# A change to a kernel

A Trainium2 kernel in Tile. Each change is traced through the code before it is run; then its result is given, and at the end why.

## The inputs

From the reference program:

~~~python
D_MODEL = 1024
BATCH = 1
SEQ = 512
DEPTH = 1
N_META = 16
CHUNK = 64
N_PAD = CHUNK - N_META
GLA_HEADS = 4
GLA_DK = 128
GLA_DV = 256
GLA_KEY = GLA_HEADS * GLA_DK
GLA_VAL = GLA_HEADS * GLA_DV
GATE_RANK = 16
GATE_TAU = 16.0
SSM_WIDTH = D_MODEL
SSM_GROUP = 16
SSM_GROUPS = SSM_WIDTH // SSM_GROUP
SSM_STATE = 64
D_FF = 4 * D_MODEL
EPS = 1e-6
Q_END = GLA_KEY
K_END = Q_END + GLA_KEY
V_END = K_END + GLA_VAL
R_END = V_END + GLA_VAL
A_END = R_END + GATE_RANK
U_END = A_END + SSM_WIDTH
G1_END = U_END + D_MODEL
IN_WIDTH = G1_END + D_MODEL
kernel_name = "hybrid_gla_s5_gated_block"
~~~

The reference program's inputs, by name, type and shape:

~~~text
x: float32 [1, 512, 1024]
meta_tokens: float32 [16, 1024]
g_mix_pre: float32 [1, 1024]
w_in: float32 [1, 1024, 6160]
w_gate_up: float32 [1, 16, 512]
b_gate: float32 [1, 512]
gla_norm_g: float32 [1, 4, 256]
w_o_gla: float32 [1, 1024, 1024]
a_re: float32 [1, 64, 64]
a_im: float32 [1, 64, 64]
log_step: float32 [1, 64]
b_re: float32 [1, 64, 64, 16]
b_im: float32 [1, 64, 64, 16]
c_re: float32 [1, 64, 16, 64]
c_im: float32 [1, 64, 16, 64]
d_skip: float32 [1, 1024]
w_glu: float32 [1, 1024, 2048]
b_glu: float32 [1, 2048]
w_out: float32 [1, 1024, 1024]
g_mix_post: float32 [1, 1024]
g_ffn_pre: float32 [1, 1024]
w_ff1: float32 [1, 1024, 4096]
w_ff2: float32 [1, 4096, 1024]
g_ffn_post: float32 [1, 1024]
~~~

## The kernel

This version passes the check below. Parts that the changes do not touch are left out, as marked.

~~~python
from contextlib import ExitStack
from itertools import zip_longest
import concourse.bass as bass
import concourse.tile as tile
from concourse import mybir
from concourse._compat import with_exitstack
from concourse.masks import make_identity
F32 = mybir.dt.float32
F32R = mybir.dt.float32r
I32 = mybir.dt.int32
AF = mybir.ActivationFunctionType
ALU = mybir.AluOpType
PSUM = bass.MemoryType.PSUM
DRAM = bass.MemoryType.DRAM
P = 128
D = 1024
KT = D // P
SEQ = 512
NM = 16
NT = NM + SEQ
HALVES = ((0, 256), (256, NT))
TT = SEQ // P
HEADS = 4
# ... lines 24 to 29 left out
LEAD = 32
TAIL = 56
TAU = 16.0
CH = 64
T8 = 8
NCK = NT // T8
NST = NCK - 1
# ... lines 37 to 41 left out
C_Q, C_K, C_V, C_R, C_A, C_U, C_ZG, C_ZS = 0, 512, 1024, 2048, 3072, 3088, 4112, 5136
@with_exitstack
def hybrid_block(ctx: ExitStack, tc: tile.TileContext, io, out: bass.AP):
    nc = tc.nc
    V, S, G = nc.vector, nc.scalar, nc.gpsimd
    pinned = [False]
    class PE:
        @staticmethod
        def matmul(*args, **kw):
            ins = nc.tensor.matmul(*args, **kw)
            return tc.keep_in_program_order(ins) if pinned[0] else ins
# ... lines 53 to 63 left out
    def mk(pool, shape, dt=F32, tag=None, **kw):
        count[0] += 1
        name = f"{tag or 'x'}_{count[0]}"
        size = 1
        for n in shape[1:]:
            size *= n
        if pool not in lined or size % LINE == 0:
            return pool.tile(shape, dt, tag=tag or name, name=name, **kw)
        t = pool.tile([shape[0], -(-size // LINE) * LINE], dt, tag=tag or name, name=name, **kw)[:, :size]
        if len(shape) == 2:
            return t
        dims = " ".join("abcd"[: len(shape) - 1])
        return t.rearrange(f"p ({dims}) -> p {dims}", **dict(zip("abcd", shape[1:])))
    def f32(t):
        return t.bitcast(F32)
    def pool(name, bufs=1, space=None, stack=None, side="left", padded=False):
        kw = {"side": side} if space is None else {"space": space}
        if space != DRAM:
            kw["reuse_waits"] = "tile"
        made = (stack or ctx).enter_context(tc.tile_pool(name=name, bufs=bufs, **kw))
        if padded:
            lined.append(made)
        return made
    cst = pool("cst", padded=True)
    wp = pool("wp", padded=True)
    dr = pool("dr", space=DRAM)
    ps_mm = pool("ps_mm", bufs=4, space=PSUM)
    ps_sm = pool("ps_sm", bufs=4, space=PSUM)
    cst.tile([P, LEAD], F32, tag="lead", name="lead")
    pool("top", side="right").tile([P, TAIL], F32, tag="tail", name="tail")
    warm = mk(cst, [P, 1], tag="warm")
    V.memset(warm, 1.0)
    epst = mk(cst, [P, 1], tag="epst")
    V.memset(epst, EPS)
    ident = mk(cst, [P, P], tag="ident")
    make_identity(nc, ident)
# ... lines 100 to 107 stand in the diff
        n = ssum.shape[0]
        parts = mk(pl, [n, 4], tag=tag + "_r", bufs=2)
        a, hm, b, hb = (parts[:, i : i + 1] for i in range(4))
        bias, half = epst[:n], -0.5 * EPS
        if more is not None:
            V.tensor_scalar(b, more, 1.0 / D, EPS, op0=ALU.mult, op1=ALU.add)
            V.tensor_scalar(hb, more, -0.5 / D, -0.5 * EPS, op0=ALU.mult, op1=ALU.add)
            bias, half = b, hb
        S.activation(a, ssum, AF.Sqrt, scale=1.0 / D, bias=bias)
        V.tensor_scalar(hm, ssum, -0.5 / D, half, op0=ALU.mult, op1=ALU.add)
        V.reciprocal(y, a)
        V.scalar_tensor_tensor(a, y, hm, y, op0=ALU.mult, op1=ALU.mult)
        return V.scalar_tensor_tensor(y, a, 1.5, y, op0=ALU.add, op1=ALU.mult)
    def rsqrt(y, ms, pl, tag):
        shape = [ms.shape[0], *ms.shape[1:]]
        V.tensor_scalar(y.bitcast(I32), ms.bitcast(I32), -0.5, -550020641.0, op0=ALU.mult, op1=ALU.add)
        a = mk(pl, shape, tag=f"{tag}_a")
        for i in range(3):
            V.tensor_mul(a, y, y)
            V.scalar_tensor_tensor(a, a, 0.5, ms, op0=ALU.mult, op1=ALU.mult)
            V.scalar_tensor_tensor(y, a, -1.5, y, op0=ALU.add, op1=ALU.mult)
    def split_hi(dst, src, scale=1.0):
        S.activation(dst, src, AF.Copy, scale=scale)
    def raw_w(src):
        kt, n = src.shape[0] // P, src.shape[1]
        raw = mk(wp, [P, kt, P], tag="wraw", bufs=3)
        return nc.sync.dma_start(raw[:, :, :n], src.rearrange("(k p) n -> p k n", p=P)), raw
    def split_w_hi(raw):
        hi = mk(wp, [P, raw.shape[1], P], F32R, tag="whi", bufs=3)
        split_hi(hi, raw)
        return hi
    def split_w_lo(raw, hi):
        lo = mk(wp, [P, raw.shape[1], P], F32R, tag="wlo", bufs=3)
        V.tensor_sub(lo, raw, f32(hi))
        return lo
    def split_w(raw):
        hi = split_w_hi(raw)
        return hi, split_w_lo(raw, hi)
    def load_w(src):
        return [split_w(raw_w(src[:, c : c + P])[1]) for c in range(0, src.shape[1], P)]
    def mm3(ps, whi, wlo, xhi, xlo, kt, within=None):
        for k in range(kt):
            if within and k == within[0]:
                within[1]()
            PE.matmul(ps, whi(k), xhi(k), start=(k == 0), stop=False)
            PE.matmul(ps, whi(k), xlo(k), start=False, stop=False)
            last = PE.matmul(ps, wlo(k), xhi(k), start=False, stop=(k == kt - 1))
        return last
    def feat_tile(w, xh, xl, c0, c1, ps, m=P, kt=KT, within=None):
        hi, lo = w
        return mm3(ps, lambda k: hi[:, k, :m], lambda k: lo[:, k, :m], lambda k: xh[:, k, c0:c1], lambda k: xl[:, k, c0:c1], kt, within)
    def turned_tokens(src, n, q, tag):
        pv = bank(tag).rearrange("p (k t) -> p k t", k=4)
        for k in range(4):
            PE.transpose(pv[:, k, :n], src[:, (4 * q + k) * P : (4 * q + k + 1) * P], ident[:n, :n])
        return pv[:, :, :n]
    def transpose_tokens(src, n, hi, lo, col, tag="mm"):
        for q in range(2):
            pv = turned_tokens(src, n, q, tag)
            dst = slice(4 * q, 4 * q + 4)
            split_hi(hi[:, dst, col : col + n], pv)
            V.tensor_sub(lo[:, dst, col : col + n], pv, f32(hi)[:, dst, col : col + n])
    def cmul(pl, orr, oi, ar, ai, br, bi, shape, tag, eng=V, bufs=1):
        ta = mk(pl, shape, tag=tag + "a", bufs=bufs)
        tb = mk(pl, shape, tag=tag + "b", bufs=bufs)
# ... lines 173 to 175 left out
        ta = mk(pl, shape, tag=tag + "a", bufs=bufs)
        tb = mk(pl, shape, tag=tag + "b", bufs=bufs)
# ... lines 178 to 180 left out
    def erot(E, n, m, pl):
# ... lines 182 to 184 left out
        ta = mk(pl, bc, tag="mta")
        tb = mk(pl, bc, tag="epb")
# ... lines 187 to 190 left out
    skept = ExitStack()
    pq = pool("pq", stack=skept, side="right")
    s5 = ExitStack()
    p5 = pool("p5", stack=s5, side="right")
    st5 = ExitStack()
    qc = pool("qc", stack=st5, side="right")
    s1 = ExitStack()
    px = pool("px", stack=s1, padded=True)
    pinned[0] = True
    xh, xl = (mk(px, [P, KT, LINE + SEQ], F32R, tag=t)[:, :, :NT] for t in ("xh", "xl"))
    w_in = io["w_in"][0]
    sg = ExitStack()
    pg = pool("pg", stack=sg)
    ud = mk(dr, [NBLK, GB, HG, T8, NCK], tag="ud")
    scale_rows = []
    def u_took(ps, ut, q, raw=False):
        a = HALVES[q][0]
        src = ps.rearrange("p (c s) -> p s c", s=T8)
        first, n = NM // T8, 32
        parts = [(first + a // T8, 0, n)]
        if q:
            parts.append((0, n, first))
        for to, c, n in parts:
            dst, got = ut[:, :, to : to + n], src[:, :, c : c + n]
            if raw:
                V.tensor_mul(dst, got, scale_rows[0][:, :, to : to + n])
            else:
                S.copy(dst, got)
    def u_half(w, ut, q):
        a, b = HALVES[q]
        ps = bank("mm")
# ... lines 222 to 226 left out
        return mk(pg, shape, tag="ut", bufs=3)
# ... lines 228 to 237 left out
    N = 64
    ab = mk(qc, [P, 3, N], tag="ab")
    tri = mk(pg, [P, TT, P], I32, tag="tri")
    def scratch():
        return mk(pg, [P, TT, P], tag="sc0", bufs=1)
    trif = scratch()
    G.memset(trif, 1.0)
    G.affine_select(out=trif, in_=trif, pattern=[[0, TT], [1, P]], compare_op=ALU.is_ge, fill=0.0, base=0, channel_multiplier=-1)
# ... lines 246 to 249 left out
    class Noted:
        def __init__(self):
            self.ops = []
        def __getattr__(self, name):
            return lambda *args, **kw: self.ops.append(lambda: getattr(V, name)(*args, **kw))
    def sc2(o, i, a, b, op0, op1):
        N_.tensor_scalar(o, i, a, b, op0=op0, op1=op1)
    def fma(o, i, a, c):
        N_.scalar_tensor_tensor(o, i, a, c, op0=ALU.mult, op1=ALU.add)
    def vexp(x, n, tag):
# ... lines 260 to 263 left out
        sc2(k, x, 1.4426950408889634, MAGIC, ALU.mult, ALU.add)
        sc2(k, k, MAGIC, None, ALU.subtract, ALU.bypass)
# ... lines 266 to 268 left out
        for c in (1.3981999507e-3, 8.3334519073e-3, 4.1665795894e-2, 1.6666665459e-1, 5.0000001201e-1):
            N_.scalar_tensor_tensor(e, e, c, r, op0=ALU.add, op1=ALU.mult)
        N_.scalar_tensor_tensor(e, e, 1.0, r, op0=ALU.add, op1=ALU.mult)
        sc2(e, e, 1.0, None, ALU.add, ALU.bypass)
        sc2(k.bitcast(I32), k, 127.0, 8388608.0, ALU.add, ALU.mult)
# ... lines 274 to 282 left out
    th, mag, j, r, r2, sn, cs, t1, t2, t3, ct, sn2, zr, den = (mk(qc, [P, N], tag=t) for t in ("th", "mag", "j", "r", "r2", "sn", "cs", "t1", "t2", "t3", "ct", "sn2", "zr", "den"))
    def denominator():
        N_.tensor_mul(den, are, are)
        N_.tensor_mul(t3, aim, aim)
        N_.tensor_add(den, den, t3)
        N_.reciprocal(den, den)
    def angle():
        sc2(j, th, 0.6366197723675814, MAGIC, ALU.mult, ALU.add)
        sc2(j, j, MAGIC, None, ALU.subtract, ALU.bypass)
# ... lines 292 to 295 left out
    def sine():
        sc2(sn, r2, -1.9515295891e-4, 8.3321608736e-3, ALU.mult, ALU.add)
        N_.tensor_mul(sn, sn, r2)
        N_.scalar_tensor_tensor(sn, sn, -1.6666654611e-1, r2, op0=ALU.add, op1=ALU.mult)
        N_.scalar_tensor_tensor(sn, sn, 1.0, r, op0=ALU.add, op1=ALU.mult)
    def cosine():
        sc2(cs, r2, 2.443315711809948e-5, -1.388731625493765e-3, ALU.mult, ALU.add)
        N_.tensor_mul(cs, cs, r2)
        N_.scalar_tensor_tensor(cs, cs, 4.166664568298827e-2, r2, op0=ALU.add, op1=ALU.mult)
        N_.scalar_tensor_tensor(cs, cs, -0.5, r2, op0=ALU.add, op1=ALU.mult)
        sc2(cs, cs, 1.0, None, ALU.add, ALU.bypass)
    def quadrant():
        sc2(t1, j, 0.25, MAGIC, ALU.mult, ALU.add)
        sc2(t1, t1, MAGIC, None, ALU.subtract, ALU.bypass)
        fma(j, t1, -4.0, j)
        N_.scalar_tensor_tensor(t1, j, -1.0, j, op0=ALU.mult, op1=ALU.max)
        sc2(t2, t1, -1.0, 2.0, ALU.mult, ALU.add)
        N_.tensor_mul(j, j, t2)
        sc2(t1, t1, -1.0, 1.0, ALU.mult, ALU.add)
    def turned_():
        N_.tensor_mul(ct, cs, t1)
        N_.tensor_mul(t2, sn, j)
        N_.tensor_mul(sn2, sn, t1)
        N_.tensor_mul(t3, cs, j)
        N_.tensor_sub(ct, ct, t2)
        N_.tensor_add(sn2, sn2, t3)
    def ratio():
# ... lines 323 to 325 left out
        sc2(zr, lr, -1.0, None, ALU.add, ALU.bypass)
        N_.tensor_mul(t2, li, aim)
        N_.tensor_mul(t1, zr, are)
        N_.tensor_mul(r, li, are)
        N_.tensor_mul(t3, zr, aim)
        N_.tensor_add(t1, t1, t2)
        N_.tensor_sub(r, r, t3)
        N_.tensor_mul(nat[:, FR, :], t1, den)
        N_.tensor_mul(nat[:, FI, :], r, den)
    def eighth():
        for i in range(3):
            N_.tensor_mul(t1, ct, ct)
            N_.tensor_mul(t2, sn2, sn2)
            N_.scalar_tensor_tensor(sn2, ct, 2.0, sn2, op0=ALU.mult, op1=ALU.mult)
            N_.tensor_sub(ct, t1, t2)
            N_.tensor_mul(mag, mag, mag)
        N_.tensor_mul(t1, ct, ct)
        N_.tensor_mul(t2, sn2, sn2)
        N_.tensor_add(t1, t1, t2)
        sc2(t1, t1, -0.5, 1.5, ALU.mult, ALU.add)
        N_.tensor_mul(nat[:, E8R, :], ct, t1)
        N_.tensor_mul(nat[:, E8I, :], sn2, t1)
# ... lines 348 to 361 left out
    sx = ExitStack()
    pxt = pool("pxt", stack=sx, padded=True)
# ... lines 364 to 366 left out
    nc.scalar.dma_start(g8, io["g_cols"])
    xT = mk(pxt, [P, KT, NT], tag="xT")
    rh, rl = (mk(pxt, [P, KT, LINE + SEQ], F32R, tag=t)[:, :, :NT] for t in ("rh", "rl"))
    raws, xts, loaded = [mk(wp, [P, KT, P], tag="wraw", bufs=3) for _ in range(2)], {}, None
    def behind():
        return tc.issue_after(loaded.ins) if loaded else ExitStack()
    def first_w(queue, i, k, n):
        return queue.dma_start(raws[i][:, k : k + n], w_in[k * P : (k + n) * P, C_U + i * P : C_U + (i + 1) * P].rearrange("(k p) n -> p k n", p=P))
# ... lines 375 to 378 left out
    for i, k, n in (("x", 0, 1), ("x", 1, 1), (0, 2, 2), ("x", 2, 2), (1, 2, 2), ("x", 4, 2), (0, 4, 4), (1, 4, 4), ("x", 6, 2)):
        with behind():
            if i == "x":
                loaded = nc.sync.dma_start(xT[:, k : k + n, :256], io["x_cols0"][:, k : k + n])
            else:
                loaded = first_w(nc.sync, i, k, n)
    idle = bank()
    def busy(n, cols=256):
        for _ in range(n):
            PE.matmul(idle[:, :cols], ones[:, :P], ones[:, :cols], start=True, stop=True)
    def x_load(t):
        n = NM if t == TT else P
        xt = mk(pxt, [P, D], tag="xt", bufs=5)
        xts[t] = xt, n
        return nc.sync.dma_start(xt[:n], io["meta_tokens"] if t == TT else io["x"][0, t * P : (t + 1) * P, :])
    early = []
    for kind, i in (("h", 0), ("h", 4), ("a", 0), ("u", 2), ("x", 0), ("x", 1), ("x", 2), ("x", 3), ("x", 4), ("u", 3), ("u", 4), ("w", 0), ("g", 0), ("u", 5), ("c", 0), ("u", 6), ("u", 7)):
        with behind():
            if kind == "x":
                loaded = x_load(i)
            elif kind == "h":
                loaded = nc.sync.dma_start(xT[:, i : i + 4, 256:], io["x_cols1"][:, i : i + 4])
            elif kind == "a":
                loaded = nc.sync.dma_start(ab, io["a_step"])
            elif kind == "w":
                wraw = mk(pg, [P, KT, 16], tag="waraw")
                loaded = nc.sync.dma_start(wraw, w_in[:, C_A : C_A + 16].rearrange("(k p) n -> p k n", p=P))
            elif kind == "g":
                wgu = scratch()[:96].rearrange("p a b -> p (a b)")
                loaded = nc.sync.dma_start(wgu, io["w_gates"])
# ... lines 409 to 411 left out
            else:
                loaded, raw = raw_w(w_in[:, C_U + i * P : C_U + (i + 1) * P])
# ... lines 414 to 417 left out
    rs = mk(pxt, [P, TT + 1], tag="xrs")
    rows = mk(pxt, [P, NT], tag="xrows")
    scale_rows.append(mk(pxt, [P, T8, NCK], tag="xrowp"))
    V, S = InOrder(nc.vector), InOrder(nc.scalar)
# ... lines 422 to 428 left out
    def squared(i):
        xt, n = xts[i]
# ... lines 431 to 435 left out
        S.activation(a, ms, AF.Sqrt, scale=1.0 / D, bias=epst)
# ... lines 437 to 440 left out
        V.scalar_tensor_tensor(y, a, 1.5, y, op0=ALU.add, op1=ALU.mult)
# ... lines 442 to 448 left out
    def rows_of(q, ps):
        a, b = HALVES[q]
        S.copy(rows[:, a:b], ps[:, : b - a])
        src = ps.rearrange("p (c s) -> p s c", s=T8)
# ... lines 453 to 463 left out
    def low(q, ks):
        cols = slice(*HALVES[q])
        for k in ks:
            kk = slice(k, k + 2)
            V.tensor_sub(xl[:, kk, cols], xT[:, kk, cols], f32(xh)[:, kk, cols])
    def raw_product(w, q, ps, within=None):
# ... lines 470 to 482 left out
    w0, w1 = (tuple(mk(wp, [P, KT, P], F32R, tag=t, bufs=3) for t in ("whi", "wlo")) for _ in range(2))
    for k in range(KT):
        taken_raw(k, 0)
        for w, raw in zip((w0, w1), raws):
# ... lines 487 to 590 left out
        S.activation(ga, ga, AF.Exp, scale=-1.0)
        S.activation(ga, ga, AF.Ln, bias=1.0)
# ... lines 593 to 601 left out
    AHEAD = 2
# ... lines 603 to 605 left out
    def early_slot(before, after):
        n = at[0]
        at[0] += 1
        raw = raws[7] if n == 0 else raw_w(dense[n + AHEAD][0])[1]
        hi = split_w_hi(raw)
        for go in (before, after):
# ... lines 612 to 615 left out
            if hi is not None:
                ready[n + AHEAD] = hi, split_w_lo(raw, hi)
                hi = None
# ... lines 619 to 639 left out
    def gate_slot(c0, m, dst, tile_of=None):
# ... lines 641 to 651 left out
        return mk(pg, [P, NT], tag="ut", bufs=3)[:, :SEQ]
# ... lines 653 to 688 left out
        for dst, src in ((Lr, lam[:, 0]), (Li, lam[:, 1])):
# ... lines 690 to 704 left out
        S.activation(CA, CA, AF.Copy, scale=sgn)
# ... lines 706 to 741 left out
    sums = [(1.45, lambda h=h: decay_sums(h)) for h in range(HEADS)]
    for i, (n, c) in enumerate(((1, 1.2), (2, 1.4), (4, 2.4))):
        jobs.append(sums[i])
        jobs.append((c, lambda n=n: chunk_powers(n)))
# ... lines 746 to 775 left out
    class Head:
# ... lines 777 to 861 left out
        def scores(self):
# ... lines 863 to 865 left out
            pv = ps.rearrange("p (t c) -> p t c", t=TT)
            for t in range(TT):
                a, b = t * P, t * P + CH
                PE.matmul(pv[:CH, t, :CH], kin[:, a:b], qin[:, a:b], start=True, stop=True)
                PE.matmul(pv[:CH, t, CH:], kx[:, t, :], qx[:, t, :], start=True, stop=True)
                PE.matmul(pv[CH:, t, CH:], kin[:, b : b + CH], qin[:, b : b + CH], start=True, stop=True)
            V.copy_predicated(sc[:CH], tri[:CH], pv[:CH])
            V.copy_predicated(sc[CH:, :, CH:], tri[CH:, :, CH:], pv[CH:, :, CH:])
        def states(self):
            self.st = []
            for t in range(0, TT, 2):
                pst = bank().rearrange("p (t v) -> p t v", t=2)
                for i in range(t, t + 2):
                    k, v = (self.ktok[:, i - 1, :], self.vtok[:, i - 1, :]) if i else (self.kmeta, self.vmeta)
                    PE.matmul(pst[:, i % 2], k, v, start=True, stop=True)
                for i in range(t, t + 2):
# ... lines 882 to 884 left out
                    else:
                        self.held = V.scalar_tensor_tensor(st, self.st[-1], self.dec[:, i - 1 : i], pst[:, i % 2], op0=ALU.mult, op1=ALU.add)
                    self.st.append(st)
        def outputs(self):
            sc = scb[0]
            oss = mk(pgb, [P, TT], tag="oss", bufs=2)
            ops = [bank().rearrange("p (t v) -> p t v", t=2) for _ in range(2)]
            for t in range(TT):
                po = ops[t // 2][:, t % 2]
                PE.matmul(po, sc[:, t, :], self.vtok[:, t, :], start=True, stop=False)
                PE.matmul(po, self.qg[:, t * P : (t + 1) * P], self.st[t], start=False, stop=True)
            for t in range(TT):
                osq = mk(pgb, [P, DV], tag="osq", bufs=1)
                S.activation(osq, ops[t // 2][:, t % 2], AF.Square, accum_out=oss[:, t : t + 1])
            V.tensor_scalar(oss, oss, 1.0 / DV, EPS, op0=ALU.mult, op1=ALU.add)
            ors = mk(pgb, [P, TT], tag="ors", bufs=2)
            rsqrt(ors, oss, pgb, "orr")
            self.on = mk(pgb, [P, TT, DV], tag="on")
            for t in range(TT):
                S.activation(self.on[:, t], ops[t // 2][:, t % 2], AF.Copy, scale=ors[:, t : t + 1])
        def turn_outputs(self):
            for v in range(2):
                m = 2 * self.h + v
                ps = bank()
                for t in range(TT):
                    PE.transpose(ps[:, t * P : (t + 1) * P], self.on[:, t, v * P : (v + 1) * P], ident)
                oT = mk(pgb, [P, SEQ], tag="oT", bufs=2)
                S.activation(oT, ps, AF.Copy, scale=vecs[:, V_GN + m : V_GN + m + 1])
                nc.gpsimd.dma_start(og_dram[m], oT)
    class Block:
        def __init__(self, blk):
            self.blk = blk
            self.gs = slice(blk * GB, (blk + 1) * GB)
# ... lines 918 to 922 left out
        def tables(self):
# ... lines 924 to 927 left out
            S.copy(self.M2[:, :, 0], CA[:, self.gs])
# ... lines 929 to 931 left out
            for g0 in (0, 4):
                gg = slice(g0, g0 + 4)
# ... lines 934 to 936 left out
                yield
            V.tensor_mul(M1, B, lr)
            yield
# ... lines 940 to 942 left out
            yield
        def turns(self):
            S.copy(d0[:, :, 1:], prm[:, M8 - FR, self.gs].unsqueeze(2).to_broadcast([P, GB, NST - 1]))
            self.E = mk(b5, [P, 2, GB, NST], tag="E")
            S.copy(self.E[:, :, :, :9], E8[:, :, self.gs, :])
# ... lines 948 to 950 left out
            for n in (8, 16, 32):
                yield
                erot(self.E, n, n, b5)
        def kernels(self):
            ps = bank()
            for j in range(GB // 2):
                for e in range(2):
                    g = 2 * j + e
                    PE.matmul(ps[32 * j : 32 * j + 32, e * P : (e + 1) * P], BA[:, self.blk * GB + 2 * j : self.blk * GB + 2 * j + 2, :].rearrange("p g h -> p (g h)"), self.M2[:, g, 0:8, :].rearrange("p l h -> p (l h)"), start=True, stop=True)
            krow = mk(b5, [P, P], tag="krow", bufs=1)
            S.copy(krow, ps[:, :P])
            V.copy_predicated(krow, odd, ps[:, P : 2 * P])
            V.scalar_tensor_tensor(krow[:, :HG], i16, vecs[:, V_D + self.blk : V_D + self.blk + 1], krow[:, :HG], op0=ALU.mult, op1=ALU.add)
            nc.gpsimd.dma_start(kpad[self.gs].rearrange("g h l -> (g h) l")[:, 112:], krow)
        def scan(self):
# ... lines 966 to 971 left out
            def exchanged(src, gg):
                S.copy(vs[:64, gg], src[64:])
                S.copy(vs[64:, gg], src[:64])
            for g0 in range(0, GB, 4):
                ps = bank()
                pv = ps[:, : 4 * NST].rearrange("p (g c) -> p g c", g=4)
                for g in range(4):
                    PE.matmul(pv[:, g], self.M1[:, g0 + g].rearrange("p c n -> p (c n)"), U[:, g0 + g, :NST], start=True, stop=True)
                gg = slice(g0, g0 + 4)
                V.tensor_mul(v[:, gg], pv, E[:, 0, gg])
                exchanged(pv, gg)
# ... lines 983 to 985 left out
            V.tensor_tensor_scan(flat, d0.rearrange("p g c -> p (g c)"), flat, 0.0, op0=ALU.mult, op1=ALU.add)
            yield
            X = self.X = mk(b5, [P, GB, NST], tag="X", bufs=1)
            exchanged(v, slice(0, GB))
# ... lines 990 to 992 left out
        def output(self):
            y = bank()
            yv = y.rearrange("p (j n) -> p j n", j=4)
            for j in range(4):
                for part in range(2):
                    for e in range(2):
                        g = 4 * e + j
                        if part:
# ... lines 1001 to 1003 left out
                        PE.matmul(yv[64 * e : 64 * e + 64, j], a, b, start=(part == 0), stop=(part == 1))
            q = mk(pq, [P, SEQ], tag="q", bufs=1)
            S.activation(q, y, AF.Square, scale=0.044715**0.5)
            V.scalar_tensor_tensor(q, q, 1.0, y, op0=ALU.add, op1=ALU.mult)
            S.activation(q, q, AF.Sigmoid, scale=1.5957691216057308)
            self.q = mk(pq, [P, T8, 4, HG], tag="qt", bufs=1)
            V.tensor_mul(self.q.rearrange("p t j h -> p j t h"), q.rearrange("p (j t h) -> p j t h", j=4, t=T8), yv.rearrange("p j (t h) -> p j t h", t=T8))
        def turn_output(self, last=False):
            ps = bank()
            for i in range(4):
                PE.transpose(ps[:, i * P : (i + 1) * P], self.q[:, 2 * i : 2 * i + 2].rearrange("p t j h -> p (t j h)"), ident)
            if last:
                self.qT = mk(pq, [P, SEQ], tag="qT", bufs=1)
                pv = ps.rearrange("p (i e c) -> p e i c", e=2, c=CH)
                for t in range(2):
                    for e in range(2):
                        dst = self.qT[64 * e : 64 * e + 64].rearrange("p (i t c) -> p t i c", t=2, c=CH)[:, t]
                        (S.copy if t == e else V.tensor_copy)(dst, pv[64 * t : 64 * t + 64, e])
                return
            qT = mk(pq, [P, 4, 2, CH], tag="qT", bufs=1)
            S.copy(qT.rearrange("p i e c -> p (i e c)"), ps)
            for t in range(2):
                for e in range(2):
                    dst = qd[self.blk][64 * e : 64 * e + 64].rearrange("p (i t c) -> p t i c", t=2, c=CH)[:, t]
                    nc.gpsimd.dma_start(dst, qT[64 * t : 64 * t + 64, :, e])
    def r_slot(m):
        def go(w):
            ps = bank("mm")
# ... lines 1032 to 1034 left out
            sg_ = mk(po_, [P, SEQ], tag="rs", bufs=2)
# ... lines 1036 to 1038 left out
            split_hi(ogh[:, m], sg_)
            V.tensor_sub(ogl[:, m], sg_, f32(ogh)[:, m])
        dense.append((cols("w_in", C_R + m * P), go))
    def o_slot(m):
        def go(w):
            ps = bank("mm")
# ... lines 1045 to 1052 left out
        dense.append((cols("w_o_gla", m * P), go))
    heads, blocks = [], [Block(b) for b in range(NBLK)]
    for h in range(HEADS):
        heads.append(Head(h))
# ... lines 1057 to 1068 left out
    first = blocks[0].tables()
    jobs.extend((c, lambda: next(first, None)) for c in (2.6, 1.4, 1.2, 2.6))
    early_slot(2.2, 2.2)
    early_slot(2.2, 100.0)
    assert not jobs and next(first, None) is None
    sga.close()
    sgb = ExitStack()
    pgb = pool("pgb", stack=sgb)
    NS = 80
    metas = [mk(pgb, [NS, DV + P], F32R, tag=f"meta{i}") for i in range(2)]
    for t in metas:
        S.copy(t, scb[0][:NS].rearrange("p a b -> p (a b)")[:, : DV + P])
# ... lines 1081 to 1110 left out
    V, S = nc.vector, nc.scalar
    for b, blk in enumerate(blocks):
# ... lines 1113 to 1147 left out
            last.turn_outputs()
        if b == HEADS:
            sgb.close()
            sg.close()
            so = ExitStack()
            po_ = pool("po", stack=so, padded=True)
            ogh = mk(po_, [P, KT, SEQ], F32R, tag="ogh")
            ogl = mk(po_, [P, KT, SEQ], F32R, tag="ogl")
        next(following, None)
        if b < NBLK - 1:
            slot()
        if this:
            this.scores()
            this.states()
        blocks[b - 1].turn_output()
        next(following, None)
    slot()
    blocks[-1].output()
    slot()
    blocks[-1].turn_output(last=True)
    while at[0] < len(dense):
        slot()
    so.close()
# ... lines 1171 to 1180 stand in the diff
    gl = mk(pgl, [P, KT, SEQ], F32R, tag="gl")
    for m in range(KT):
        if m == NBLK - 1:
            q = blocks[m].qT
        else:
            q = mk(pgl, [P, SEQ], tag="qi", bufs=4)
# ... lines 1187 to 1194 stand in the diff
            ps = bank("mm")
            feat_tile(w, gh, gl, 0, SEQ, ps)
            s_ = mk(pgl, [P, SEQ], tag="ms", bufs=2)
            S.activation(s_, ps, AF.Sigmoid, bias=vecs[:, V_BGLU + 8 + m : V_BGLU + 9 + m])
            zt = mk(pgl, [P, SEQ], tag="zi", bufs=2)
# ... lines 1200 to 1205 stand in the diff
            feat_tile(w, gh, gl, 0, SEQ, ps)
            t = mk(pgl, [P, SEQ], tag="ti", bufs=2)
# ... lines 1208 to 1234 stand in the diff
        return rs
    sf = ExitStack()
    pf = pool("pf", stack=sf, side="right", padded=True)
    hh = mk(pf, [P, KT, SEQ], F32R, tag="hh")
# ... lines 1239 to 1303 stand in the diff
        fv = f[:, 4 * jj : 4 * jj + 4].rearrange("p (j k) t -> p k j t", k=2)
        return fv[:, 0, :, :HT], fv[:, 1, :, :HT], fv[:, 0, :, HT:], fv[:, 1, :, HT:]
    def early_sums(jj):
        a11, a12, a21, a22 = quarters(jj)
        V.tensor_add(s1[:, 2 * jj : 2 * jj + 2], a21, a22)
        V.tensor_sub(a21, a11, a21)
    spw = ExitStack()
    pw2 = pool("pw2", stack=spw)
    def weight_sums(j):
        raw = mk(pw2, [P, 2, D], tag="w2raw", bufs=2)
        nc.gpsimd.dma_start(raw, w2[2 * j * P : (2 * j + 2) * P, :].rearrange("(k p) n -> p k n", p=P))
        t_ = mk(pw2, [P, 4, 512], tag="w2t", bufs=2)
        V.tensor_sub(t_[:, 0], raw[:, 0, 512:], raw[:, 0, :512])
        V.tensor_sub(t_[:, 1], raw[:, 1, 512:], t_[:, 0])
        V.tensor_sub(t_[:, 2], raw[:, 1, 512:], raw[:, 0, 512:])
        V.tensor_sub(t_[:, 3], raw[:, 1, :512], t_[:, 1])
        nc.gpsimd.dma_start(td2[:, j].rearrange("i p n -> p i n"), t_)
    def relu2(m, ps):
        r_ = mk(pff, [P, SEQ], tag="relu", bufs=2)
        S.activation(r_, ps, AF.Relu)
        return V.tensor_mul(f[:, m], r_, r_)
    for w, ps in zip(ws, pss):
        feat_tile(w, hh, hl, 256, 512, ps[:, 256:])
    pinned[0] = False
    for m, ps in enumerate(pss):
        relu2(m, ps)
    j = 0
    for m in range(EARLY, MF):
        ps = bank("mm")
        feat_tile(load_w(w1[:, m * P : (m + 1) * P])[0], hh, hl, 0, SEQ, ps)
        squared = relu2(m, ps)
        if m % 4 == 3:
            early_sums(m // 4)
        while j < NJ and EARLY + j * (MF - EARLY) // NJ <= m:
            with tc.issue_after(squared.ins):
                weight_sums(j)
            j += 1
    spw.close()
    sf.close()
    po_ = pool("pout", side="right", padded=True)
    gff = mk(po_, [P, D], tag="gff")
    hts = [mk(po_, [P, D], tag=f"h{t}") for t in range(TT)]
    cs_ = [mk(po_, [P, D], tag=f"c{t}") for t in range(TT)]
    p5 = [mk(po_, [P, 512], tag=f"p5{t}") for t in range(2)]
    X, Y, Z = ([bank(tag) for _ in range(2)] for tag in ("sm", "sm", "mm"))
    later = []
    def operands(a, b, jj):
        raw = mk(wp, [P, 2, 512], tag="wraw", bufs=3)
        nc.sync.dma_start(raw, b)
        bh, bl = (mk(wp, [P, 2, 512], F32R, tag=t, bufs=3) for t in ("whi", "wlo"))
        halved = S.activation(bh, raw, AF.Copy)
        if later and jj % 2:
            with tc.issue_after(halved.ins):
                nc.scalar.dma_start(*later.pop(0))
        V.tensor_sub(bl, raw, f32(bh))
        ah, al = (mk(pff, [P, 2, HT], F32R, tag=t, bufs=3) for t in ("fh", "fl"))
        split_hi(ah, a)
        V.tensor_sub(al, a, f32(ah))
        return ah, al, bh, bl
    def step(acc, t, ops, first, last):
        ah, al, bh, bl = ops
        ts_ = slice(t * P, (t + 1) * P)
        for q in range(2):
            for i, (a, b) in enumerate(((ah, bh), (ah, bl), (al, bh))):
                PE.matmul(acc[t], a[:, q, ts_], b[:, q, :], start=first and q == 0 and i == 0, stop=last and q == 1 and i == 2, skip_group_check=True)
    def b_of(k, n):
        return lambda jj: w2.rearrange("(j k p) n -> k p j n", k=2, p=P)[k, :, 2 * jj : 2 * jj + 2, n * 512 : (n + 1) * 512]
    def t_of(i):
        return lambda jj: td2[i - 1, 2 * jj : 2 * jj + 2].rearrange("j p n -> p j n")
    def a_of(i):
        return lambda jj: quarters(jj)[i]
    def s1_of(jj):
        return s1[:, 2 * jj : 2 * jj + 2]
    def product(acc, a, b, first, beside=None, last=False, closes=False):
        held = []
        for jj in range(NJ // 2):
            ops = operands(a(jj), b(jj), jj)
            if beside:
                beside(jj)
            if last and jj >= NJ // 2 - 2:
                held.append(ops)
                continue
            for t in range(2):
                step(acc, t, ops, first and jj == 0, jj == NJ // 2 - 1)
        return held
    def take(dst, acc):
        for t in range(2):
            S.copy(dst[t], acc[t])
    def to_s2(jj):
        a11 = quarters(jj)[0]
        V.tensor_sub(a11, s1_of(jj), a11)
    def to_s4(jj):
        a11, a12 = quarters(jj)[:2]
        V.tensor_sub(a12, a12, a11)
    left, right = slice(0, 512), slice(512, D)
    sm = [mk(po_, [P, 2], tag=f"ffacc{t}") for t in range(TT)]
    def half(t, n, src):
        ns = slice(n * 512, (n + 1) * 512)
        squares(po_, sm[t], 1 - n, src)
        V.tensor_mul(cs_[t][:, ns], src, gff[:, ns])
    def store(t):
        rs = row_scale(po_, sm[t], "ff")
        for n in range(2):
            ns = slice(n * 512, (n + 1) * 512)
            V.scalar_tensor_tensor(cs_[t][:, ns], cs_[t][:, ns], rs, hts[t][:, ns], op0=ALU.mult, op1=ALU.add)
            for i, queue in enumerate((nc.sync, nc.scalar if t == 3 else nc.gpsimd)):
                queue.dma_start(out[0].rearrange("(c t) d -> t c d", t=T8)[2 * t + i, :, ns], cs_[t][i * CH : (i + 1) * CH, ns])
# ... lines 1411 to 1413 left out
    later.append((gff, io["g_ffn_post"][0].partition_broadcast(P)))
    later.extend((hts[t], h_dram[t]) for t in range(TT))
    product(Y, s1_of, t_of(1), True, to_s2)
    take(p5, Y)
    product(X, a_of(0), t_of(2), False)
    take([c[:, right] for c in cs_[:2]], X)
    product(Z, a_of(1), b_of(1, 0), True, closes=True)
    for t in range(2):
        V.tensor_add(cs_[t][:, left], cs_[t][:, left], Z[t])
    product(X, a_of(2), t_of(3), False, to_s4)
    take([c[:, right] for c in cs_[2:]], X)
    for t in range(2):
        V.tensor_add(cs_[2 + t][:, right], cs_[2 + t][:, right], p5[t])
        half(2 + t, 1, cs_[2 + t][:, right])
        half(t, 0, cs_[t][:, left])
    product(Y, a_of(1), b_of(1, 1), False, closes=True)
    for t in range(2):
        V.tensor_add(cs_[t][:, right], cs_[t][:, right], Y[t])
        half(t, 1, cs_[t][:, right])
        store(t)
    held = product(X, a_of(3), t_of(4), False, last=True)
    for t in range(2):
        for i, ops in enumerate(held):
            step(X, t, ops, False, i == len(held) - 1)
        half(2 + t, 0, X[t])
        store(2 + t)
def laid_out(np, given):
# ... lines 1441 to 1447 stand in the diff
    ct = [m.transpose(2, 0, 1).reshape(64, 1024) for m in (cr, ci)]
    for name, (one, two) in (("b_cols", bt), ("c_cols", ct)):
        rows[name] = np.stack([np.concatenate([one, two]), np.concatenate([two, one])])
    tokens = np.concatenate([a["x"][0], a["meta_tokens"]]).T.reshape(8, P, NT).transpose(1, 0, 2)
    rows["x_cols0"], rows["x_cols1"] = tokens[:, :, :256], tokens[:, :, 256:]
# ... lines 1453 to 1461 stand in the diff
    import numpy as np
    import concourse.bacc as bacc
    from concourse.bass_utils import run_bass_kernel_spmd
    nc = bacc.Bacc("TRN2", target_bir_lowering=False, num_devices=1)
    arrays, io = {}, {}
    for name, a in laid_out(np, inputs).items():
        a = np.ascontiguousarray(a)
        arrays[f"in_{name}_dram"] = a
        io[name] = nc.dram_tensor(f"in_{name}_dram", a.shape, mybir.dt.from_np(a.dtype), kind="ExternalInput").ap()
    shape, dtype = _OUTS[0]
    res = nc.dram_tensor("out_0_dram", shape, mybir.dt.from_np(np.dtype(dtype)), kind="ExternalOutput").ap()
    with tile.TileContext(nc) as tc:
        hybrid_block(tc, io, res)
    r = run_bass_kernel_spmd(nc, [arrays], core_ids=[0])
    return r.results[0]["out_0_dram"]
~~~

## The check

Each version is built for the chip and then run in the instruction-level simulator with its race detector on. The run must end, and the outputs must be finite and agree with the reference within bounds. A version can fail by a data race, a semaphore race, a deadlock, NaN or inf, wrong values, a read of memory that it has not written, or a refusal by the build. The simulator fills memory that was never written with NaN and refuses most reads of bytes that still belong to an earlier tile. Tile gives a tile its slot at its first write; tiles of one tag take their slots in the order in which the code first writes them, while other ready work may be reordered; a deadlock over slots is found when the kernel is built. The race detector takes semaphore waits and drains, with what follows from them, as order. Queue order serves between TensorE's matmuls and transposes, except in the row-tile case below; on another engine it does not order a compute instruction's write after an earlier compute instruction's read, whatever the distance. It also counts as data races, when nothing orders them, two engines on one PSUM bank and 32-partition quadrant, reads included; two matmuls from different row tiles of one tiling mode into one bank and quadrant; and two Pool instructions in which different Q7 cores both read or both write the same 16 partitions, the cores being counted from each operand's start partition. A wait on an engine's compute instruction covers its earlier compute instructions. Most reads of SBUF or PSUM bytes last written under another tensor's name are refused, padding included.

## Change 1, to the kernel above

~~~diff
--- before.py
+++ after.py
@@ -100,8 +100,8 @@
     sgn = mk(cst, [P, 1], tag="sgn")
     G.memset(sgn[:64], 1.0)
     G.memset(sgn[64:], -1.0)
-    vecs = mk(cst, [P, 36], tag="vecs")
-    V_GN, V_BGLU, V_BGATE, V_D = 0, 8, 24, 28
+    vecs = mk(cst, [P, 44], tag="vecs")
+    V_GN, V_BGLU, V_BGATE, V_D, V_GF = 0, 8, 24, 28, 36
     def bank(tag="sm"):
         return mk(ps_mm if tag == "mm" else ps_sm, [P, 512], tag=tag)
     def root(y, ssum, pl, tag, more=None):
@@ -1171,10 +1171,22 @@
     sb5.close()
     s5.close()
     s1.close()
+    HT = SEQ // 2
+    A11, A12, A22, S2, S3, S4, S1 = range(7)
+    ORDER = (A11, A12, S1, S2, S4, S3, A22)
     sw = ExitStack()
     pw = pool("pw", stack=sw, padded=True)
-    mh = mk(pw, [P, KT, SEQ], F32R, tag="mh")
-    ml = mk(pw, [P, KT, SEQ], F32R, tag="ml")
+    ah, al = {}, {}
+    for i in ORDER:
+        for side in (ah, al):
+            side[i] = mk(pw, [P, 4, HT], F32R, tag="aq", bufs=14)
+    def b_slot():
+        return [mk(pw, [P, 4, 512], F32R, tag=t, bufs=3) for t in ("bh", "bl")]
+    b1, b2_, b5_ = (b_slot() for _ in range(3))
+    w_out = io["w_out"][0]
+    tdo = mk(dr, [3, 4, P, 512], tag="tdo")
+    swo = ExitStack()
+    pwo = pool("pwo", stack=swo, padded=True)
     sgl = ExitStack()
     pgl = pool("pgl", stack=sgl, side="right", padded=True)
     gh = mk(pgl, [P, KT, SEQ], F32R, tag="gh")
@@ -1187,8 +1199,38 @@
             nc.gpsimd.dma_start(q, qd[m])
         split_hi(gh[:, m], q)
         V.tensor_sub(gl[:, m], q, f32(gh)[:, m])
+    def split_to(hi, lo, src):
+        split_hi(hi, src)
+        V.tensor_sub(lo, src, f32(hi))
+    def out_weights(j):
+        raw = mk(pwo, [P, 2, D], tag="woraw", bufs=1)
+        nc.gpsimd.dma_start(raw, w_out[2 * j * P : (2 * j + 2) * P, :].rearrange("(k p) n -> p k n", p=P))
+        w11, w12, w21, w22 = (raw[:, k, n : n + 512] for k in range(2) for n in (0, 512))
+        t1, t2, t3, t4 = (mk(pgl, [P, SEQ], tag="qi", bufs=4) for _ in range(4))
+        V.tensor_sub(t1, w12, w11)
+        V.tensor_sub(t2, w22, t1)
+        V.tensor_sub(t3, w22, w12)
+        V.tensor_sub(t4, w21, t2)
+        for (hi, lo), src in ((b1, w11), (b2_, w21), (b5_, t1)):
+            split_to(hi[:, j], lo[:, j], src)
+        for i, t in enumerate((t2, t3, t4)):
+            nc.gpsimd.dma_start(tdo[i, j], t)
+    def mixed(c, i, src):
+        m = src.rearrange("p (h t) -> p h t", h=2)
+        if i == 0:
+            split_to(ah[A11][:, c], al[A11][:, c], m[:, 0])
+            return
+        e, o = mixed.even, m
+        split_to(ah[A12][:, c], al[A12][:, c], o[:, 0])
+        split_to(ah[A22][:, c], al[A22][:, c], o[:, 1])
+        V.tensor_add(o[:, 1], e[:, 1], o[:, 1])
+        V.tensor_sub(e[:, 1], e[:, 0], e[:, 1])
+        V.tensor_sub(e[:, 0], o[:, 1], e[:, 0])
+        V.tensor_sub(o[:, 0], o[:, 0], e[:, 0])
+        for n, part in ((S1, o[:, 1]), (S2, e[:, 0]), (S4, o[:, 0]), (S3, e[:, 1])):
+            split_to(ah[n][:, c], al[n][:, c], part)
     wg = io["w_glu"][0]
-    for c in range(0, D, 256):
+    for c4, c in enumerate(range(0, D, 256)):
         ss_ = []
         for i, w in enumerate(load_w(wg[:, D + c : D + c + 256])):
             m = c // P + i
@@ -1200,6 +1242,8 @@
             nc.sync.dma_start(zt, zs[m])
             V.tensor_mul(s_, s_, zt)
             ss_.append(s_)
+        if c4 == 3:
+            out_weights(3)
         for i, w in enumerate(load_w(wg[:, c : c + 256])):
             m = c // P + i
             ps = bank("mm")
@@ -1208,27 +1252,19 @@
             nc.sync.dma_start(t, td[m])
             V.scalar_tensor_tensor(ss_[i], ps, vecs[:, V_BGLU + m : V_BGLU + m + 1], ss_[i], op0=ALU.add, op1=ALU.mult)
             V.tensor_add(ss_[i], ss_[i], t)
-            split_hi(mh[:, m], ss_[i])
-            V.tensor_sub(ml[:, m], ss_[i], f32(mh)[:, m])
+            mixed.even = ss_[0].rearrange("p (h t) -> p h t", h=2)
+            mixed(c4, i, ss_[i])
+        if c4 < 3:
+            out_weights(c4)
     sgl.close()
+    swo.close()
     skept.close()
     h_dram = mk(dr, [TT, P, D], tag="hd")
-    gpost = mk(pw, [P, D], tag="gpost")
-    gffn = mk(pw, [P, D], tag="gffn")
-    nc.scalar.dma_start(gpost, io["g_mix_post"][0].partition_broadcast(P))
-    nc.scalar.dma_start(gffn, io["g_ffn_pre"][0].partition_broadcast(P))
-    woh = mk(pw, [P, KT, D], F32R, tag="woh")
-    wol = mk(pw, [P, KT, D], F32R, tag="wol")
-    for k in range(KT):
-        raw = mk(wp, [P, D], tag="wraw", bufs=3)
-        nc.sync.dma_start(raw, io["w_out"][0][k * P : (k + 1) * P, :])
-        split_hi(woh[:, k], raw)
-        V.tensor_sub(wol[:, k], raw, f32(woh)[:, k])
     def squares(pl, acc, i, src):
         junk = mk(pl, [P, 512], tag="junk", bufs=2)
         S.activation(junk, src, AF.Square, accum_out=acc[:, i : i + 1])
-    def sums(pl, tag):
-        return mk(pl, [P, 2], tag=tag + "acc", bufs=2)
+    def sums(pl, tag, bufs=2):
+        return mk(pl, [P, 2], tag=tag + "acc", bufs=bufs)
     def row_scale(pl, acc, tag):
         rs = mk(pl, [P, 1], tag=tag + "rs", bufs=2)
         root(rs, acc[:, 1:2], pl, tag, more=acc[:, 0:1])
@@ -1239,65 +1275,121 @@
     hl = mk(pf, [P, KT, SEQ], F32R, tag="hl")
     spt = ExitStack()
     pt = pool("pt", stack=spt, side="right", padded=True)
-    def w_out_passes(t, pss, order):
+    gpost = mk(pt, [P, D], tag="gpost")
+    nc.scalar.dma_start(gpost, io["g_mix_post"][0].partition_broadcast(P))
+    Yo, Xo = ([bank("mm") for _ in range(2)] for _ in range(2))
+    Zo = [bank() for _ in range(2)]
+    def out_product(acc, i, b, t, first=False):
         ts_ = slice(t * P, (t + 1) * P)
-        for k, n in order:
-            ns = slice(n * 512, (n + 1) * 512)
-            PE.matmul(pss[n], mh[:, k, ts_], woh[:, k, ns], start=(k == 0), stop=False)
-            PE.matmul(pss[n], mh[:, k, ts_], wol[:, k, ns], start=False, stop=False)
-            PE.matmul(pss[n], ml[:, k, ts_], woh[:, k, ns], start=False, stop=(k == KT - 1))
-            yield
-    def h_rows(t, pss):
-        xt = mk(pt, [P, D], tag="xt", bufs=2)
+        for k in range(4):
+            for n, (x_, w_) in enumerate(((ah[i], b[0]), (ah[i], b[1]), (al[i], b[0]))):
+                PE.matmul(acc[t], x_[:, k, ts_], w_[:, k], start=first and k == 0 and n == 0, stop=k == 3 and n == 2, skip_group_check=True)
+    def later_b(src):
+        hi, lo = b_slot()
+        for jj in range(2):
+            raw = mk(wp, [P, 2, 512], tag="wraw", bufs=3)
+            nc.sync.dma_start(raw, src(jj))
+            split_to(hi[:, 2 * jj : 2 * jj + 2], lo[:, 2 * jj : 2 * jj + 2], raw)
+        return hi, lo
+    def sums_of(i):
+        return lambda jj: tdo[i, 2 * jj : 2 * jj + 2].rearrange("j p n -> p j n")
+    w22_of = lambda jj: w_out.rearrange("(j k p) n -> k p j n", k=2, p=P)[1, :, 2 * jj : 2 * jj + 2, 512:]
+    sides = slice(0, 512), slice(512, D)
+    accs = [sums(pt, "wo", 4) for _ in range(TT)]
+    xts_ = {}
+    def row_tile():
+        return f32(mk(pw, [P, 4, HT], F32R, tag="aq", bufs=14)).rearrange("p a b -> p (a b)")
+    def rows_x(t):
+        xt = xts_[t] = mk(pt, [P, D], tag="xt", bufs=2)
         for i in range(2):
             nc.sync.dma_start(xt[i * CH : (i + 1) * CH], io["x"][0].rearrange("(c t) d -> t c d", t=T8)[2 * t + i])
-        acc = sums(pt, "wo")
-        ht = mk(pt, [P, D], tag="ht", bufs=2)
-        for n in range(2):
-            ns = slice(n * 512, (n + 1) * 512)
-            squares(pt, acc, n, pss[n])
-            V.tensor_mul(ht[:, ns], pss[n], gpost[:, ns])
-        rs = row_scale(pt, acc, "wo")
+    def out_half(t, n, i, src=None):
+        dst = rows_[t][:, sides[n]]
+        src = dst if src is None else src
+        squares(pt, accs[t], i, src)
+        V.tensor_mul(dst, src, gpost[:, sides[n]])
+    def h_rows(t):
+        ht, xt = rows_[t], xts_[t]
+        rs = row_scale(pt, accs[t], "wo")
         hn = mk(pt, [P, D], tag="hn", bufs=2)
         acc = sums(pt, "hn")
         for n in range(2):
-            ns = slice(n * 512, (n + 1) * 512)
-            V.scalar_tensor_tensor(ht[:, ns], ht[:, ns], rs, xt[:, ns], op0=ALU.mult, op1=ALU.add)
-            squares(pt, acc, n, ht[:, ns])
-            V.tensor_mul(hn[:, ns], ht[:, ns], gffn[:, ns])
+            V.scalar_tensor_tensor(ht[:, sides[n]], ht[:, sides[n]], rs, xt[:, sides[n]], op0=ALU.mult, op1=ALU.add)
+            squares(pt, acc, n, ht[:, sides[n]])
         nc.gpsimd.dma_start(h_dram[t], ht)
         rs = row_scale(pt, acc, "hn")
-        V.tensor_scalar(hn[:, :512], hn[:, :512], rs, None, op0=ALU.mult)
-        S.activation(hn[:, 512:], hn[:, 512:], AF.Copy, scale=rs)
+        V.tensor_scalar(hn[:, :512], ht[:, :512], rs, None, op0=ALU.mult)
+        S.activation(hn[:, 512:], ht[:, 512:], AF.Copy, scale=rs)
         return hn
-    hns = []
-    for t in range(TT):
-        pss = [bank("mm") for _ in range(2)]
-        order = [(k, n) for n in range(2) for k in range(KT)]
-        if t == 0:
-            order = [(k, n) for k in range(KT) for n in range(2)]
-        for i, _ in enumerate(w_out_passes(t, pss, order)):
-            if i == 2 and t >= 2:
-                transpose_tokens(hns[t - 2], P, hh, hl, (t - 2) * P, "sm")
-        hns.append(h_rows(t, pss))
-    EARLY = 3
+    def turn_rows(t):
+        col = slice(t * P, (t + 1) * P)
+        for q in range(2):
+            pv = turned_tokens(hns[t], P, q, "sm")
+            for k in range(4):
+                kk = 4 * q + k
+                g = vecs[:, V_GF + kk : V_GF + kk + 1]
+                S.activation(hh[:, kk, col], pv[:, k], AF.Copy, scale=g)
+                V.scalar_tensor_tensor(hl[:, kk, col], pv[:, k], g, f32(hh)[:, kk, col], op0=ALU.mult, op1=ALU.subtract)
+    hns, rows_ = {}, {}
+    for t in range(2):
+        out_product(Xo, A11, b1, t, True)
+    for t in range(2):
+        rows_[t] = row_tile()
+        S.copy(rows_[t][:, sides[0]], Xo[t])
+    b6 = later_b(sums_of(0))
+    for t in range(2):
+        out_product(Zo, A12, b2_, t, True)
+        V.tensor_add(rows_[t][:, sides[0]], rows_[t][:, sides[0]], Zo[t])
+        out_half(t, 0, 0)
+        rows_x(t)
+    b3 = later_b(w22_of)
+    rows_[2], rows_[3] = row_tile(), row_tile()
+    for t in range(2):
+        out_product(Yo, S1, b5_, t, True)
+    p5o = row_tile()
+    for t in range(2):
+        S.copy(p5o[:, sides[t]], Yo[t])
+    b7 = later_b(sums_of(1))
+    for t in range(2):
+        out_product(Xo, S2, b6, t)
+        S.copy(rows_[t][:, sides[1]], Xo[t])
+    b4 = later_b(sums_of(2))
+    for t in range(2):
+        out_product(Yo, S4, b3, t)
+        V.tensor_add(rows_[t][:, sides[1]], rows_[t][:, sides[1]], Yo[t])
+        out_half(t, 1, 1)
+        hns[t] = h_rows(t)
+    for t in range(2):
+        out_product(Xo, S3, b7, t)
+        S.copy(rows_[2 + t][:, sides[1]], Xo[t])
+    for t in range(2):
+        V.tensor_add(rows_[2 + t][:, sides[1]], rows_[2 + t][:, sides[1]], p5o[:, sides[t]])
+        out_half(2 + t, 1, 0)
+        rows_x(2 + t)
+    for t in range(2):
+        out_product(Xo, A22, b4, t)
+        turn_rows(t)
+        out_half(2 + t, 0, 1, Xo[t])
+        hns[2 + t] = h_rows(2 + t)
+    EARLY = 4
     w1 = io["w_ff1"][0]
     w2 = io["w_ff2"][0]
-    ws = load_w(w1[:, : EARLY * P])
+    ws = load_w(w1[:, : 3 * P])
+    kept_w = [t[:, :2].rearrange("p a (k n) -> p (a k) n", n=P) for t in b_slot()]
+    raw = raw_w(w1[:, 3 * P : EARLY * P])[1]
+    split_to(*kept_w, raw)
+    ws.append(kept_w)
     pss = [bank("mm") for _ in ws]
     for i, (w, ps) in enumerate(zip(ws, pss)):
-        within = None
-        if i == EARLY - 1:
-            within = (4, lambda: transpose_tokens(hns[3], P, hh, hl, 3 * P, "sm"))
+        within = (6, lambda: turn_rows(3)) if i == 2 else None
         feat_tile(w, hh, hl, 0, 256, ps[:, :256], within=within)
-        if i == 0:
-            transpose_tokens(hns[2], P, hh, hl, 2 * P, "sm")
+        if i == 1:
+            turn_rows(2)
     spt.close()
     sw.close()
     pff = pool("pff", padded=True)
     f = mk(pff, [P, MF, SEQ], tag="f")
     NJ = MF // 2
-    HT = SEQ // 2
     s1 = mk(pff, [P, NJ, HT], tag="s1")
     td2 = mk(dr, [4, NJ, P, 512], tag="t2d")
     def quarters(jj):
@@ -1441,7 +1533,7 @@
     a = {name: np.asarray(given[name]) for name in _INS + _LAID}
     ar, ai, br, bi, cr, ci = (a[name][0] for name in ("a_re", "a_im", "b_re", "b_im", "c_re", "c_im"))
     step = np.broadcast_to(a["log_step"][0], (64, 64))
-    rows = {"vecs": np.concatenate([a[n][0].reshape(-1, P) for n in ("gla_norm_g", "b_glu", "b_gate", "d_skip")]).T}
+    rows = {"vecs": np.concatenate([a[n][0].reshape(-1, P) for n in ("gla_norm_g", "b_glu", "b_gate", "d_skip", "g_ffn_pre")]).T}
     rows["a_step"] = np.stack([np.concatenate([m.T, m]) for m in (ar, ai)] + [np.concatenate([step, step.T])], axis=1)
     rows["b_rows"] = np.stack([m.reshape(64, 64, 2, 8).transpose(2, 0, 3, 1).reshape(P, 8, 64) for m in (br, bi)], axis=1)
     bt = [m.transpose(1, 0, 2).reshape(64, 1024) for m in (br, bi)]
@@ -1453,9 +1545,9 @@
     rows["w_gates"] = np.concatenate([a["w_gate_up"][0]] * 6)
     rows["g_cols"] = a["g_mix_pre"][0].reshape(8, P).T
     return {**{name: a[name] for name in _INS}, **rows}
-_LAID = ["g_mix_pre", "w_gate_up", "gla_norm_g", "b_glu", "b_gate", "d_skip", "a_re", "a_im", "log_step", "b_re", "b_im", "c_re", "c_im"]
+_LAID = ["g_mix_pre", "g_ffn_pre", "w_gate_up", "gla_norm_g", "b_glu", "b_gate", "d_skip", "a_re", "a_im", "log_step", "b_re", "b_im", "c_re", "c_im"]
 _INS = [
-    "x", "meta_tokens", "w_in", "w_o_gla", "w_glu", "w_out", "g_mix_post", "g_ffn_pre", "w_ff1", "w_ff2", "g_ffn_post",
+    "x", "meta_tokens", "w_in", "w_o_gla", "w_glu", "w_out", "g_mix_post", "w_ff1", "w_ff2", "g_ffn_post",
 ]
 _OUTS = [((1, SEQ, D), "float32")]
 def kernel(**inputs):
~~~

### Trace

1. The diff, hunk by hunk.
   - `vecs` goes from 36 to 44 columns, with `V_GF = 36`.
   - `mh`/`ml` give way to 14 `aq` tiles (A and S quarters) and `bh`/`bl` with three slots each. Pool `pwo` (`woraw`) and DRAM `tdo` are new.
   - `out_weights` and `mixed` are added and called in the GLU loop.
   - The direct w_out product becomes seven products over banks `Xo`, `Yo` (tag mm) and `Zo` (tag sm).
   - `turn_rows` applies the g_ffn_pre gain per feature.
   - `EARLY` goes from 3 to 4, and the fourth weight is kept in a `b_slot` of `pw`. `HT` is defined earlier.
   - The host adds `g_ffn_pre` to `vecs` and drops it from `_INS`.

2. Host columns. gla_norm_g gives 8 columns, b_glu 16 (from 8), b_gate 4 (24) and d_skip 8 (28), so g_ffn_pre starts at 36 and ends at 44. `V_GF + kk` reads 36..43. The old reader of `io["g_ffn_pre"]` is removed with `gffn`. This agrees.

3. The algebra of `mixed`. Here e0=A11, e1=A21, o0=A12 and o1=A22. In order: o1=A21+A22=S1; e1=A11-A21=S3; e0=S1-A11=S2; o0=A12-S2=S4. A11, A12 and A22 are split out before they are overwritten. At i=0 the function returns after A11, and `ss_[0]` stays unmodified until i=1. Every source has a writer.

4. Weights. t1=w12-w11, t2=w22-t1, t3=w22-w12, t4=w21-t2. Calls run with j=0,1,2 after trips 0..2 and with j=3 inside trip 3, so all four j are written to `b1`, `b2_`, `b5_` and `tdo`. `sums_of(0..2)` reads t2, t3 and t4 in that order.

5. The products. Xo holds P1, and rows 0 and 1 left become P1+P2. Yo holds P5, copied to `p5o` before P3 is added. Xo then gains P6, and right = U2+P5+P3. Xo gains P7, and rows 2 and 3 right = U3+P5. Xo gains A22·t4, and left = U3+P4 with the sign folded into t4. Each accumulator starts once and owns a bank. The Trainium skill's page on PSUM says a matmul without first_mm adds where the bit is set, so the later groups add correctly.

6. Could banks deadlock? Four mm slots hold Xo and Yo. `pss[0]` and `pss[1]` can use Yo's slots, freed by the adds on rows 0 and 1. `pss[2]` and `pss[3]` need Xo's slots, freed by `out_half(2 + t, 0, 1, Xo[t])`, which waits on no later matmul. `Zo` leaves two sm slots for `turned_tokens`. No cycle appears.

7. Tag slots. `aq` has 14 tiles, then `row_tile` is called five times. `rows_[0]` and `rows_[1]` take the slots of ah/al[A11] after its products. The next rows take those of A12, and `p5o` takes one of S1's, since its tile comes after S1's matmuls. These fit. `bh`/`bl` have three live pairs; b6 replaces b1, b3 replaces b2_, b7 replaces b5_, b4 follows b6, and the kept weight follows b3.

8. Space during GLU. wp is 36,864; pw is 14·4096 + 6·8192 = 106,496; pwo is 8,192; pgl is 32,768+8,192+3·4,096 = 53,248; the printed pq tags are 6,144. The sum is 210,944 of about 212,992. `lead`, `tail`, `ident`, `vecs` and the small tiles add over 1,000. The allocation of `ones` and the value of `LINE` are left out, so the total cannot be closed and a refusal for space stays possible.

9. The kept weight. `kept_w` lies in `pw`, and `sw.close()` comes before `for w, ps in zip(ws, pss): feat_tile(w, hh, hl, 256, 512, ps[:, 256:])`, which reads `ws[3]`. Is that a fault? Releases depend on all accessors, so later tiles over those bytes may simply wait. The first writer of `f` comes after these matmuls in code. Whether the builder accepts a read after its pool closes is not shown, so this is a risk without a verdict.

10. Consequences of `EARLY = 4`, in unchanged code. The first four tiles go through `for m, ps in enumerate(pss): relu2(m, ps)`, which calls no `early_sums`. Then `for m in range(EARLY, MF)` runs m=4, 5, 6, 7 and onward, with `if m % 4 == 3: early_sums(m // 4)`. The first hit is m=7, giving `early_sums(1)`; the last is m=31, giving `early_sums(7)`. Before the change the range began at m=3 and made the call `early_sums(0)`.

11. Does another line write what jj=0 needs? `early_sums(0)` is the writer of `s1[:, 0:2]` and of S3 in quarter a21. `to_s2` and `to_s4` write only a11 and a12. The first final product that reads `s1` is `product(Y, s1_of, t_of(1), True, to_s2)`, and at jj=0 `operands` runs `split_hi(ah, a)` with a = `s1[:, 0:2]`. No printed line writes those 2·256·4 = 2,048 bytes per partition under the name `s1`. What lies there is from earlier tiles such as those of `pw`, or was never written. That read is illegal on every schedule. Had it gone through, a21 would also have entered P7 unsubtracted.

12. Weighing. The missing `early_sums(0)` is certain and met at the first trip of the first final product that reads `s1`. Space (step 8) and the closed pool (step 9) could stop the build sooner, but neither is established by printed lines. The forecast is a read of `s1` columns that were never written and may still carry another tile's data.

Verdict before the run: it reads memory that it has not written, or goes out of bounds (chance of passing: 4 in 100).

### Result

The version read memory that it had not written, or went out of bounds.

~~~text
RuntimeError: Attempt to read data for sbuf tensor s1_1041_6143 (id: 828) accessed memory that's potentially conflicting with
  - bh_968_5645 (line 71, id: 767)
~~~

## Trying a fix

Steps 10 and 11 found this fault: the message's `s1_1041_6143` is the `s1` tile whose columns 0 and 1 `product(Y, s1_of, t_of(1), True, to_s2)` reads, and `bh_968_5645` is an earlier `b_slot` tile's data there, left because `EARLY = 4` drops `early_sums(0)`.

~~~diff
--- before.py
+++ after.py
@@ -1420,4 +1420,6 @@
     for m, ps in enumerate(pss):
         relu2(m, ps)
+        if m % 4 == 3:
+            early_sums(m // 4)
     j = 0
     for m in range(EARLY, MF):
~~~

With m=3 the early loop calls `early_sums(0)`, so all eight calls occur once, after the four `f` tiles each needs. The call waits through `relu2(3, ps)` for the matmuls on `kept_w`, whose bytes `s1` may cover. It adds no tile and no space. The build already passed; a second fault could show only in the last products, where the algebra in steps 3 to 5 agrees. Chance of passing: 88 in 100.

The patched version passed the check.

The run confirms that the missing call was the fault; it was not run on a chip. The patch cures it: the sums are now written and quarter a21 is subtracted. It gives up no part of the change, and `EARLY = 4` stays. The forecast says a second fault "could show only in the last products", which is false: the added `V.tensor_add` and `V.tensor_sub` run before those products and could fail too.

## Why change 1 failed

The deciding rule, from the check's text, is that most reads of SBUF or PSUM bytes last written under another tensor's name are refused. Before the change, `EARLY = 3` made m=3 the later loop's first trip, and its test `m % 4 == 3` protected these lines. By the code a chip would be harmed too: stale `bh` values would enter the products, and a21 would stay unsubtracted (not run).

The trace in hindsight. The forecast before the first run was right. Steps 10 and 11 decided it, and both hold.

The recount agrees: 36,864 + 106,496 + 8,192 + 53,248 + 6,144 = 210,944 bytes in step 8, and 2,048 bytes in step 11.

Step 8 left space open because of left-out lines, and step 9 left open the read of `ws[3]` after `sw.close()`. The patched version keeps both unchanged, so neither stops the build or fails the check. Step 11 allowed two cases, another tile's data or never written; the message settles on `bh`.

Step 7 errs on the order of the `aq` slots, without effect on the result. It places `rows_[2]` and `rows_[3]` before `p5o` by their `row_tile()` calls, but a tile gets its slot at its first write. `S.copy(p5o[:, sides[t]], Yo[t])` comes before `S.copy(rows_[2 + t][:, sides[1]], Xo[t])`, so `p5o` gets its slot first. The tiles still fit, since the products on A11, A12 and S1 come before that first write and free six slots for five tiles.

To carry over. When a constant moves iterations from a loop with a conditional side call into a prologue without it, list the indices at which the call fires before and after the change, and confirm that every slice read later still has its writer.
